# A change to a kernel

A Trainium2 kernel in raw Bass. Each change is traced through the code before it is run; then its result is given, and at the end why.

## The inputs

From the reference program:

~~~python
D_MODEL = 1024
BATCH = 1
SEQ = 256
DEPTH = 2
RMS_EPS = 1e-6
ROPE_THETA = 500000.0
Q_BLOCK = 128
A_HEADS = 8
A_KV_HEADS = 2
A_HEAD_DIM = 64
A_ROT = A_HEAD_DIM // 4
IDX_HEADS = 8
IDX_DIM = 32
IDX_ROT = IDX_DIM // 4
IDX_TOPK_MAX = 256
SC_W = 512
SC_KERNEL = 3
GM_W = 512
GM_GROUPS = 4
GM_GROUP_W = GM_W // GM_GROUPS
GM_CHUNK = 128
M_DINNER = 512
M_HEAD_DIM = 64
M_HEADS = M_DINNER // M_HEAD_DIM
M_GROUPS = 2
M_STATE = 64
M_CONV = 4
M_CHUNK = 128
M_BC = M_GROUPS * M_STATE
M_XBC = M_DINNER + 2 * M_BC
N_BRANCH = 4
BRANCH_W = 512
N_EXPERTS = 16
N_EXPERT_GROUPS = 4
EXPERTS_PER_GROUP = N_EXPERTS // N_EXPERT_GROUPS
TOP_K = 2
D_FF_EXPERT = 512
A_Q = A_HEADS * A_HEAD_DIM
A_KV = A_KV_HEADS * A_HEAD_DIM
IDX_Q = IDX_HEADS * IDX_DIM
IN_SPLITS = (A_Q, A_KV, A_KV, IDX_Q, IDX_DIM, IDX_HEADS,
             SC_W, SC_W, SC_W,
             2 * GM_W,
             M_DINNER, M_XBC, M_HEADS,
             N_BRANCH * D_MODEL)
IN_COLS = sum(IN_SPLITS)
~~~

The reference program's inputs, by name, type and shape:

~~~text
x: float32 [1, 256, 1024]
c: float32 [1, 1024]
positions: int32 [1, 256]
ada_w: float32 [2, 1024, 6144]
ada_b: float32 [2, 6144]
norm1_g: float32 [2, 1024]
w_in: float32 [2, 1024, 9008]
q_norm_g: float32 [2, 64]
k_norm_g: float32 [2, 64]
sc_conv_w: float32 [2, 3, 512]
g_v_norm_g: float32 [2, 512]
g_spatial_w: float32 [2, 4, 128, 128]
g_spatial_b: float32 [2, 4, 128]
m_conv_w: float32 [2, 4, 768]
m_conv_b: float32 [2, 768]
m_dt_bias: float32 [2, 8]
m_a_log: float32 [2, 8]
m_d: float32 [2, 8]
m_norm_g: float32 [2, 512]
w_branch: float32 [2, 4, 512, 1024]
w_out: float32 [2, 1024, 1024]
norm2_g: float32 [2, 1024]
router_w: float32 [1024, 16]
router_bias: float32 [16]
exp_w_gate: float32 [2, 16, 1024, 512]
exp_w_up: float32 [2, 16, 1024, 512]
exp_w_down: float32 [2, 16, 512, 1024]
~~~

## The kernel

This version passes the check below. Parts that the changes do not touch are left out, as marked.

~~~python
import math
from contextlib import ExitStack
import numpy as np
import concourse.bass as bass
from concourse import mybir
F32 = mybir.dt.float32
F32R = mybir.dt.float32r
I32 = mybir.dt.int32
ALU = mybir.AluOpType
ACT = mybir.ActivationFunctionType
AX_X = mybir.AxisListType.X
P = 128
D_MODEL, SEQ, DEPTH = 1024, 256, 2
TT = SEQ // P
KD = D_MODEL // P
W = 512
HK = KD // 2
EPS = 1e-6
ROPE_THETA = 500000.0
AH, AG, AD, AROT = 8, 2, 64, 16
IH, ID, IROT = 8, 32, 8
TOPK = 64
SC_K, M_K = 3, 4
GG, MH, MP, MG, MN = 4, 8, 64, 2, 64
NE, EG, EPG, FF = 16, 4, 4, 512
CT = W // P
NB = 4
CQ, CK, CV, CQI, CKI, CWI = 0, 512, 640, 768, 1024, 1056
CSB, CSC, CSX, CGU, CGV, CZ, CXBC, CDT, CG = 1064, 1576, 2088, 2600, 3112, 3624, 4136, 4904, 4912
SMALL = AG * AD * 2 + ID + IH + MH
BRANCH_ORDER = (1, 2, 0, 3)
PR = {}
PROWS = 0
for _name, _n in (("norm1", KD), ("norm2", KD), ("adab", 6 * KD), ("scw", SC_K * CT), ("gvg", CT),
                  ("mcw", M_K * 6), ("mcb", 6), ("mng", CT)):
    PR[_name] = PROWS
    PROWS += _n
BIG = 1e30
FILLS = 5 + AROT // 2 + NE + 4 + 3 * EG + 1
# ... lines 40 to 46 stand in the diff
UNITS += [("o0", 0), ("o1", 0), ("o0", 1), ("o1", 1)]
MOE0 = len(UNITS)
GATE0 = UNITS.index(("g10", 0))
SC0 = UNITS.index(("scc", 0))
PER_E = 6
UNITS_L = MOE0 + NE * PER_E
# ... lines 53 to 83 left out
    LAST_IN[_n] = None
LAST_IN[GATE0 + 1] = GATE0 - 2
# ... lines 86 to 101 stand in the diff
S_JOBS += ["scT", "states", "odT0", "odT1", "mT0", "mT1", "mT2", "mT3", "h2_0", "h2_1"]
S_JOBS += [f"rows{k}" for k in range(0, KD, 2)]
V_JOBS = ["h1_2", "h1_3", "wsT"]
V_JOBS += [f"lg{t}{i}" for t in range(TT) for i in range(4)]
V_JOBS += ["acs", "ab00", "ab01", "y0", "ab10", "ab11", "yoff", "y1", "mix0", "mix1"]
CHUNKS = [4, 5, 6, 7, 8, 9, 10, 11, 0, 1, 2, 3]
GATE_CHUNKS = 6
MOE_CHUNKS = len(CHUNKS) - GATE_CHUNKS
GATE_STEPS = [(i, j) for i in BRANCH_ORDER for j in range(2)]
SUM_OF_STEP = {2: "gate10", 3: "gate11", 4: "mod67", 6: "mod89"}
for _n, (_i, _j) in enumerate(GATE_STEPS):
    V_JOBS += [f"b{_i}{_j}{t}" for t in range(TT)] + ([SUM_OF_STEP[_n]] if _n in SUM_OF_STEP else [])
# ... lines 114 to 124 stand in the diff
def bcast(ap, axis, n):
    a = ap.unsqueeze(axis)
# ... lines 127 to 129 left out
def hybrid_trunk(nc, x, c, positions, ada_w, ada_b, norm1_g, w_in, q_norm_g, k_norm_g, sc_conv_w,
# ... lines 131 to 134 left out
    with ctx:
        place = {}
        def sb(name, shape, dt=F32):
            place[name] = (nc.sbuf_base + 31) // 32 * 32
            return ctx.enter_context(nc.sbuf_tensor(name, [P] + shape, dt))
        def part_of(whole, name, word, shape, dt=F32R):
            return nc.alloc_sbuf_tensor_at(name, [P] + shape, dt, offset=place[whole] + 4 * word)
        def sem(name):
            return ctx.enter_context(nc.semaphore(name))
        bank = ctx.enter_context(nc.psum_tensor("bank", [P, 8, W], F32))
        ring = sb("ring", [RING, HK, W])
        ada_buf = sb("ada_buf", [2, 2, W])
# ... lines 147 to 151 left out
        ada_acc = sb("ada_acc", [2, W])
        ident = sb("ident", [P])
        tri = sb("tri", [P])
        late = sb("late", [P])
        future = sb("future", [SEQ])
        ones = sb("ones", [P])
        invf = sb("invf", [AROT // 2])
        prow = sb("prow", [P])
        c_raw = sb("c_raw", [KD])
        mod_sum = sb("mod_sum", [2, 2 * KD])
        pcol = sb("pcol", [P])
        cact = sb("cact", [KD])
# ... lines 164 to 173 left out
        modc = sb("modc", [2, 2, KD])
        qk_score = sb("qk_score", [HK * W])
        qk = qk_score[:, 0:TT * (AH + AG) * AD].rearrange("p (t h d) -> p t h d", t=TT, d=AD)
# ... lines 177 to 182 left out
        qiT = sb("qiT", [2, SEQ])
# ... lines 184 to 186 left out
        xbc = sb("xbc", [6, SEQ + M_K - 1])
# ... lines 188 to 197 left out
        p_flat = P_sb[:, :, :].rearrange("p h s -> p (h s)")
        M_sb = p_flat[:, 0:1024].rearrange("p (h l) -> p h l", h=MH)
        y_sb = p_flat[:, 1024:2048].rearrange("p (t d) -> p t d", t=TT)
        xdt = p_flat[:, 2048:3072].rearrange("p (t d) -> p t d", t=TT)
# ... lines 202 to 209 stand in the diff
        oT = oT_gv[:, 0:NB * CT * SEQ].rearrange("p (i m s) -> p i m s", i=NB, m=CT)
        gv = oT_gv[:, NB * CT * SEQ:].rearrange("p (t d) -> p t d", t=TT)
        ada_sums = oT_gv[:, NB * CT * SEQ + TT * W - MOE_CHUNKS * W:]
        xbc_sc = sb("xbc_sc", [6 * SEQ + TT * MG * P])
# ... lines 214 to 217 left out
        zu = sb("zu", [TT * W + CT * SEQ])
        z_sb = zu[:, 0:TT * W].rearrange("p (t d) -> p t d", t=TT)
        rt = zu[:, 0:4 * TT * (AH + AG) * AROT // 2].rearrange(
            "p (i h f) -> p i h f", i=4, f=AROT // 2)
        prevd = sb("prevd", [W])
# ... lines 223 to 228 stand in the diff
        order = sb("order", [3, EG])
        row_id = sb("row_id", [ROWS])
# ... lines 231 to 235 left out
        w_low = part_of("ring", "w_low", 0, [RING, HK, W])
# ... lines 237 to 241 left out
        mixer_high = [early_high[n % HIGHS] if n < SC0 else sc_high[(n - SC0) % 2] if n < GATE0 else
# ... lines 243 to 269 left out
        slot_loaded = [sem(f"slot_loaded{s}") for s in range(RING)]
        units_read = sem("units_read")
# ... lines 272 to 278 stand in the diff
        s_ready, s_evac = sem("s_ready"), sem("s_evac")
        v_ready, v_evac = sem("v_ready"), sem("v_evac")
        consts, x_in, pos_in, rw_in = sem("consts"), sem("x_in"), sem("pos_in"), sem("rw_in")
        prow_in, wsraw_in, rows_in, gateb_in = sem("prow_in"), sem("wsraw_in"), sem("rows_in"), sem("gateb_in")
        dve_step, CTd_ready = sem("dve_step"), sem("CTd_ready")
        angles_ready, rope_ready = sem("angles_ready"), sem("rope_ready")
        pcol_ready, cact_ready = sem("pcol_ready"), sem("cact_ready")
        ss_ready, mean_ready, rs_ready = sem("ss_ready"), sem("mean_ready"), sem("rs_ready")
        xn_ready, modc_ready = sem("xn_ready"), sem("modc_ready")
# ... lines 288 to 300 left out
        sums_ready, gate2_ready = sem("sums_ready"), sem("gate2_ready")
# ... lines 302 to 310 left out
        columns_in = sem("columns_in")
        first_half_in, piece_rounded, piece_split = sem("first_half_in"), sem("piece_rounded"), sem("piece_split")
        w_rounded, w_split, w_split_pool = sem("w_rounded"), sem("w_split"), sem("w_split_pool")
# ... lines 314 to 318 left out
        mT_rounded = sem("mT_rounded")
        scoresT_in, scoresT_ready = sem("scoresT_in"), sem("scoresT_ready")
# ... lines 321 to 327 stand in the diff
            rows = (("norm1", norm1_g[layer]), ("norm2", norm2_g[layer]), ("adab", ada_b[layer]),
                    ("scw", sc_conv_w[layer].rearrange("k n -> (k n)")), ("gvg", g_v_norm_g[layer]),
                    ("mcw", m_conv_w[layer].rearrange("k n -> (k n)")), ("mcb", m_conv_b[layer]),
                    ("mng", m_norm_g[layer]))
            for name, src in rows:
                v = src.rearrange("(r j) -> r j", j=P)
                queue.dma_start(prow[PR[name]:PR[name] + v.shape[0], :], v).then_inc(prow_in, 16)
# ... lines 335 to 345 left out
        def _(sp):
            w_in_v = w_in.rearrange("l (k p) n -> l p k n", p=P)
            w_br_v = w_branch.rearrange("l b (k p) n -> l b p k n", p=P)
            w_a_v = w_branch.rearrange("l b (g k p) n -> l b g p k n", g=AG, p=AD)
            w_out_v = w_out.rearrange("l (k p) n -> l p k n", p=P)
            wg_v = exp_w_gate.rearrange("l e (k p) n -> (l e) p k n", p=P)
# ... lines 352 to 359 stand in the diff
                         allow_slow_non_contiguous=True).then_inc(pos_in, 16)
            sp.sem_inc(units_read, RING)
# ... lines 362 to 370 stand in the diff
                    dst = ring[:, s, :, :] if dst is None else dst
                    sp.dma_start(dst, src).then_inc(slot_loaded[s], 16)
                for n, (name, h) in enumerate(UNITS):
# ... lines 374 to 381 stand in the diff
                        load(n, w_in_v[l, :, ks, CXBC + W:CXBC + W + 256], ring[:, s, :, 256:512])
                    elif name == "B":
                        load(n, w_in_v[l, :, ks, CK:CK + 256], ring[:, s, :, 0:256])
# ... lines 385 to 391 left out
                    elif name[0:2] == "b0":
                        for g in range(AG):
                            load(n, w_a_v[l, 0, g, :, :, int(name[2]) * W:int(name[2]) * W + W],
                                 ring[AD * g:AD * g + AD, s, :, :])
                    elif name[0] == "b":
# ... lines 397 to 402 stand in the diff
                if l < DEPTH - 1:
                    sp.wait_ge(pcol_ready, l + 2)
                    load_rows(sp, l + 1)
                sp.wait_ge(group_ready, l + 1)
                sp.sem_inc(unit_turn, 1)
                for e in range(NE):
# ... lines 409 to 411 left out
                    if e == 0:
                        sp.wait_ge(units_read, l * UNITS_L + MOE0 + 1)
                        sp.dma_start(ring[:, 0, 0:2, :], wg_v[this, :, 0:2, :]).then_inc(first_half_in, 16)
# ... lines 415 to 431 left out
        def _(pool):
# ... lines 433 to 465 left out
            for l in range(DEPTH):
# ... lines 467 to 478 left out
                for n in range(POOL0, POOL1):
                    cols = columns_of(n)
# ... lines 481 to 496 left out
        def _(pe):
            mm, tr = nc.tensor.matmul, nc.tensor.transpose
# ... lines 499 to 507 left out
            for l in range(DEPTH):
# ... lines 509 to 512 left out
                def begin(kind, name):
                    assert JOBS[kind][done[kind]] == name, (name, JOBS[kind][done[kind]])
                    pe.wait_ge(EVAC[kind], l * NJ[kind] + done[kind] + 1)
                    done[kind] += 1
                    return pj(name) if kind == "proj" else ps(name)
# ... lines 518 to 526 left out
                def split_unit():
                    n = done["unit"]
                    done["unit"] += 1
                    return parts(n, n % RING)
# ... lines 531 to 535 left out
                def h_early(kk):
# ... lines 537 to 539 left out
                def tok_project(out2, w, h, c0, n, hs, shared=False, tiles=range(TT), ks=range(HK)):
                    for t in tiles:
                        for k in ks:
                            last = exact_mm(out2[t], [part[:, t * P:t * P + P] for part in hs(HK * h + k)],
                                            [part[:, k, c0:c0 + n] for part in w],
                                            h == 0 and k == 0 and not (shared and t), h == 1 and k == HK - 1)
                    return last
                def chan_project(b, w, h, c0, tiles, hs):
                    for m in tiles:
                        for k in range(HK):
                            last = exact_mm(b[:, m // 2, (m % 2) * SEQ:(m % 2) * SEQ + SEQ],
                                            [part[:, k, c0 + m * P:c0 + m * P + P] for part in w], hs(HK * h + k),
                                            h == 0 and k == 0 and m % 2 == 0, h == 1 and k == HK - 1)
                    return last
                def tok_job(name, n=W, hs=h_early):
                    b = begin("proj", name)
                    for h in range(2):
                        tok_project([b[:, t, 0:n] for t in range(TT)], split_unit(), h, 0, n, hs).then_inc(units_read, 1)
                def chan_job(name):
                    b = begin("proj", name)
                    for h in range(2):
                        chan_project(b, split_unit(), h, 0, range(CT), h_early).then_inc(units_read, 1)
                def modulate_transposes(norm):
                    for q in range(4):
# ... lines 564 to 568 left out
                        last.then_inc(s_ready if q < 2 else v_ready, 1)
                def mod_columns(name, n):
                    b = begin("v", name)
                    for i in range(2):
                        pe.wait_ge(acc_ready, l * GATE_CHUNKS + n + i + 2)
                        chunk_columns(b, 4 * i, ada_acc[:, (n + i) % 2, :]).then_inc(acc_used, 1)
                def mod_row(name, n):
                    b = begin("v", name)
                    pe.wait_ge(acc_ready, l * GATE_CHUNKS + n + 2)
                    mm(b[:, :], ones[:, :], ada_acc[:, n % 2, :], start=True, stop=True).then_inc(acc_used, 1)
# ... lines 579 to 592 stand in the diff
                if l > 0:
# ... lines 594 to 619 stand in the diff
                b = begin("s", "qiT")
                for g in range(2):
# ... lines 622 to 624 left out
                last.then_inc(s_ready, 1)
# ... lines 626 to 628 left out
                last.then_inc(s_ready, 1)
                chan_project(b_xbc, split_unit(), 1, 0, range(CT), h_early).then_inc(units_read, 1)
                def dots(t, g):
                    ns = (t + 1) * P
                    for u in range(2):
                        b = begin("s", f"dot{t}{g}{u}")
                        mm(b[:, 0:2 * ns].rearrange("p (h s) -> p h s", h=2), qiT[:, g, t * P:t * P + P],
                           kiTd[:, 2 * u:2 * u + 2, 0:ns], start=True, stop=True).then_inc(s_ready, 1)
                pe.wait_ge(s_evac, l * NSJ + S_JOBS.index("kiT") + 1 + 2)
# ... lines 638 to 640 left out
                tok_project(gv_out, split_unit(), 0, 0, W, h_early).then_inc(units_read, 1)
# ... lines 642 to 705 left out
                for i in range(4):
# ... lines 707 to 722 left out
                    for u in range(2):
                        pt = PT[:, (i + 4 * u) * 3 * P:(i + 4 * u + 1) * 3 * P]
                        mm(b[:, u * SEQ:u * SEQ + SEQ], v_sb[:, 0, :], pt[:, 0:SEQ], start=(u == 0), stop=False,
                           skip_group_check=True)
# ... lines 727 to 846 left out
                for t in range(TT):
# ... lines 848 to 850 left out
                    for k in range(KD):
                        if k % HK == 0:
                            pe.wait_ge(h2_split, l * 4 + 2 * t + k // HK + 1)
                        mm(b[0:2 * NE, ts], rw_parts[:, k, :], h2_high[:, k, ts], start=k == 0, stop=False,
                           skip_group_check=True)
                        last = mm(b[0:NE, ts], rw_parts[:, k, 0:NE], h_low[:, k, ts], start=False, stop=k == KD - 1,
                                  skip_group_check=True)
# ... lines 858 to 877 left out
                for k in range(KD):
                    b = begin("sv"[k % 2], f"rows{k}")
                    for n, (part, t) in enumerate(((xn_high, 0), (xn_high, 1), (xn_low, 0), (xn_low, 1))):
                        last = mm(b[:, 0:ROWS], part[:, t, k * P:k * P + P], pick[:, t, 0:ROWS], start=n == 0, stop=n == 3,
                                  skip_group_check=True)
                    last.then_inc(v_ready if k % 2 else s_ready, 1)
                def backs():
# ... lines 885 to 894 left out
                    for r in (1, 2, 3):
                        c0 = SEQ + EPG * (r - 1)
                        for t in range(TT):
                            last = mm(b[0:STAND[r], c0:c0 + EPG], pick[:, t, ROW_AT[r]:ROW_AT[r] + STAND[r]].bitcast(F32),
                                      rk[:, 96 + EPG * t:96 + EPG * t + EPG], start=t == 0, stop=t == TT - 1,
                                      skip_group_check=True)
# ... lines 901 to 944 left out
                def pair_half(b, n, h):
                    high, low = parts(MOE0 + n + h, (n + h) % RING)
                    for k in range(HK):
                        kk = HK * h + k
                        mm(bank[:, b, :], rows_parts[:, kk, LOW2:LOW2 + 2 * LAST_N], high[:, k, :], start=kk == 0, stop=False,
                           skip_group_check=True)
# ... lines 951 to 964 left out
                def rows_down(e):
# ... lines 966 to 972 left out
                    for j in range(2):
                        u = down_unit(e) + j
                        w = parts(MOE0 + u, u % RING)
                        for k in range(CT):
                            first, final = e % EPG == 0 and k == 0, e % EPG == EPG - 1 and k == CT - 1
                            if r == EG - 1:
                                mm(bank[:, 4 + j, :], hidT_pair[:, k, :], w[0][:, k, :], start=first, stop=False,
                                   skip_group_check=True)
# ... lines 981 to 1046 left out
        def _(act):
# ... lines 1048 to 1053 left out
            for l in range(DEPTH):
                seen = {"s": 0, "proj": 0}
# ... lines 1056 to 1065 left out
                def round_first_units():
                    act.wait_ge(units_read, l * UNITS_L + MOE0 + RING)
                    act.wait_ge(first_half_in, (l + 1) * 16)
                    high = w_high[high_at(0)]
                    for k in range(HK):
                        if k == 2:
                            act.wait_ge(slot_loaded[0], l * (16 * SLOT_L[0]) + 16 * (SLOT_MIX[0] + 1))
                        A(high[:, k, :], ring[:, 0, k, :], ACT.Copy).then_inc(
# ... lines 1074 to 1076 left out
                    act.wait_ge(slot_loaded[1], l * (16 * SLOT_L[1]) + 16 * (SLOT_MIX[1] + 1))
                    high = w_high[high_at(1)]
                    A(high[:, 0:2, :], ring[:, 1, 0:2, :], ACT.Copy).then_inc(piece_rounded, 1)
                    A(high[:, 2:, :], ring[:, 1, 2:, :], ACT.Copy).then_inc(w_rounded, 1)
                def round_mixer(n, layer=l):
                    cols = columns_of(n)
                    act.wait_ge(slot_loaded[n % RING], layer * (16 * SLOT_L[n % RING]) + 16 * LANDED[n])
                    if LAST_IN[n] is not None:
                        act.wait_ge(units_read, layer * UNITS_L + LAST_IN[n] + 1 + RING)
                    A(mixer_high[n][:, :, cols], ring[:, n % RING, :, cols], ACT.Copy).then_inc(w_rounded, 1)
                def round_after(name):
                    round_mixer(ROUND_AFTER[name])
# ... lines 1089 to 1101 stand in the diff
                def copy(dst, src):
                    return A(dst, src, ACT.Copy)
# ... lines 1104 to 1114 left out
                def first_statistics():
# ... lines 1116 to 1125 left out
                    A(merged[:, 0, :], x_sb[:, 0, :], ACT.Copy, scale=st[:, 2, 2:3]).then_inc(xn_ready, 1)
# ... lines 1127 to 1131 left out
                def second_norm(t):
                    root(2, t, half_mean, l * TT + t + 1)
                    act.wait_ge(rstd_ready, (2 * l + 1) * TT + t + 1)
                    A(merged[:, t, W:], x_sb[:, t, W:], ACT.Copy, scale=st[:, 2, 2 + t:3 + t]).then_inc(xn_ready, 1)
                def first_modulate():
                    def columns(b, k0):
                        for k in range(2):
                            last = A(hT[:, k0 + k, :], b[:, k * SEQ:k * SEQ + SEQ], ACT.Identity,
                                     scale=modc[:, 0, 0, k0 + k:k0 + k + 1], bias=modc[:, 0, 1, k0 + k:k0 + k + 1])
# ... lines 1141 to 1147 stand in the diff
                    act.wait_ge(h_odd, l * 2 + 1)
# ... lines 1149 to 1154 stand in the diff
                    rounded(4)
                    act.wait_ge(h_odd, l * 2 + 2)
                    act.sem_inc(v_evac, 2)
                    rounded(6)
                def round_normed(t):
                    act.wait_ge(xn_ready, l * 6 + 4 + 2 * t)
                    A(xn_high[:, t, :], merged[:, t, :], ACT.Copy).then_inc(xn_rounded, 1)
                def second_modulate(t):
                    act.wait_ge(modc_ready, l * 2 + 2)
                    b = job("s", f"h2_{t}")
                    for k in range(HK):
                        last = A(hT[:, k, t * P:t * P + P], b[:, k * P:k * P + P], ACT.Identity,
                                 scale=modc[:, 1, 0, k:k + 1], bias=modc[:, 1, 1, k:k + 1])
                    last.then_inc(s_evac, 1)
                if l == 0:
# ... lines 1170 to 1182 stand in the diff
                round_after("C")
                b = job("proj", "B")
                o = 2 * AG * AD
                copy(qik[:, :, IH, :], b[:, :, o:o + ID])
                copy(wdt[:, :, :], b[:, :, o + ID:o + ID + IH + MH])
                copy(v_sb[:, :, :], b[:, :, AG * AD:o])
# ... lines 1189 to 1200 stand in the diff
                A(st[:, 5, 0:16], st[:, 4, 0:16], ACT.Ln, bias=1.0)
                A(st[:, 7, 0:MH], mrow[:, 1, :], ACT.Exp).then_inc(dt_log, 1)
                round_mixer(9)
# ... lines 1204 to 1206 left out
                copy(qiT[:, :, :], b[:, :].rearrange("p (g s) -> p g s", g=2)).then_inc(s_evac, 1)
# ... lines 1208 to 1210 left out
                last.then_inc(s_evac, 1)
                b = job("proj", "xbc")
                copy(xbc[:, 0:4, M_K - 1:], b[:, :, :].rearrange("p b (m s) -> p (b m) s", m=2)
                     ).then_inc(proj_evac, 1)
                round_after("xbc")
                def relu(t, g):
                    ns = (t + 1) * P
                    for u in range(2):
# ... lines 1219 to 1222 left out
                        A(scratch[:, (n % 2) * W:(n % 2) * W + 2 * ns], b[:, 0:2 * ns], ACT.Relu).then_inc(s_evac, 1)
# ... lines 1224 to 1434 left out
        def _(dve):
            V = nc.vector
            count = [0]
            def step(ins):
                count[0] += 1
                return ins.then_inc(dve_step, 1)
            def settle():
                dve.wait_ge(dve_step, count[0])
            def arrive():
                count[0] += 1
                dve.sem_inc(dve_step, 1)
            for started in (pcol_ready, layer_done, dense_used, acc_ready, hid_made):
                dve.sem_inc(started, 1)
# ... lines 1448 to 1458 left out
                    else:
                        chain(ins)
# ... lines 1461 to 1487 stand in the diff
            settle()
            for i in range(2):
# ... lines 1490 to 1509 left out
                settle()
            step(V.tensor_scalar(ang[:, 1, :, :], ang[:, 1, :, :], math.pi / 2, None, ALU.add))
# ... lines 1512 to 1519 stand in the diff
            count[0] = 0
            for l in range(DEPTH):
                seen = [0]
                def job(name):
                    assert V_JOBS[seen[0]] == name, (name, V_JOBS[seen[0]])
                    seen[0] += 1
                    if name in BY_UNIT:
                        dve.wait_ge(units_read, l * UNITS_L + BY_UNIT[name] + 1 + RING)
                    elif name in BY_CHUNK:
                        dve.wait_ge(acc_used, l * GATE_CHUNKS + BY_CHUNK[name] + 1 + 2)
                    else:
                        dve.wait_ge(v_ready, l * NVR + V_PLAIN.index(name) + 1)
                    return ps(name)
                def evacuated():
                    dve.wait_ge(v_evac, l * NVJ + seen[0] + 2)
                def split_unit(n, slot, high, cols=slice(0, W), layer=l):
                    dve.wait_ge(w_rounded, layer * UNITS_L + n + 1)
                    V.tensor_tensor(w_low[:, slot, :, cols], ring[:, slot, :, cols], high[:, :, cols], ALU.subtract
                                    ).then_inc(w_split, 1)
                def split_mixer(n, layer=l):
                    split_unit(n, n % RING, mixer_high[n], columns_of(n), layer)
# ... lines 1541 to 1544 left out
                def mean(layer):
                    dve.wait_ge(ss_ready, layer + 1)
# ... lines 1547 to 1553 left out
                def mod_cols(norm, layer):
                    a0 = (0 if norm == 1 else 3) * KD
                    step(V.tensor_tensor(modc[:, norm - 1, 1, :], mod_sum[:, norm - 1, 0:KD], col("adab", a0, KD),
                                         ALU.add))
                    step(V.tensor_tensor(modc[:, norm - 1, 0, :], mod_sum[:, norm - 1, KD:], col("adab", a0 + KD, KD),
                                         ALU.add))
                    settle()
                    V.scalar_tensor_tensor(out=modc[:, norm - 1, 0, :], in0=modc[:, norm - 1, 0, :], scalar=1.0,
                                           in1=col(f"norm{norm}", 0, KD), op0=ALU.add, op1=ALU.mult
                                           ).then_inc(modc_ready, 1)
                    dve.wait_ge(modc_ready, layer * 2 + norm)
                def first_modulate(b, k0):
                    for k in range(2):
                        last = V.tensor_scalar(hT[:, k0 + k, :], b[:, k * SEQ:k * SEQ + SEQ],
# ... lines 1568 to 1575 stand in the diff
                    V.tensor_tensor(h_low[:, ks, :], hT[:, ks, :], h_high[:, ks, :], ALU.subtract).then_inc(h_split, 1)
                def second_modulate(t, ks=range(HK)):
                    b = job(f"h2_{2 + t}") if ks[0] == 0 else ps(f"h2_{2 + t}")
                    for k in ks:
                        kk = HK + k
                        last = V.tensor_scalar(hT[:, kk, t * P:t * P + P], b[:, k * P:k * P + P],
                                               modc[:, 1, 0, kk:kk + 1], modc[:, 1, 1, kk:kk + 1],
# ... lines 1583 to 1590 stand in the diff
                    dve.wait_ge(pcol_ready, layer + 2)
# ... lines 1592 to 1622 stand in the diff
                    cos = bcast(rope[:, 1, :, 0:AROT // 2:freq_step], 2, nh)
                    tmp = [rt[:, i, 0:TT * nh, 0:half].rearrange("p (t h) f -> p t h f", t=TT) for i in range(4)]
# ... lines 1625 to 1631 left out
                    if done is None:
                        step(last)
# ... lines 1634 to 1642 stand in the diff
                dve.wait_ge(rows_in, (l + 1) * (6 * 16))
                r16 = lambda i: st[:, i, 0:16].rearrange("p (t h) -> p t h", t=TT)
                step(V.tensor_tensor(r16(6), wdt[:, :, IH:], bcast(mrow[:, 0, :], 1, TT), ALU.add))
                step(V.tensor_scalar(wdt[:, :, 0:IH], wdt[:, :, 0:IH], float(np.float32(IH ** -0.5 * ID ** -0.5)),
                                     None, ALU.mult))
                settle()
# ... lines 1649 to 1657 stand in the diff
                step(V.tensor_tensor(sq, qk2, qk2, ALU.mult))
                settle()
# ... lines 1660 to 1801 left out
                scx = pj("scx").rearrange("p b (m s) -> p (b m) s", m=2)
# ... lines 1803 to 2310 left out
~~~

## The check

Each version is built for the chip and then run in the instruction-level simulator with its race detector on. The run must end, and the outputs must be finite and agree with the reference within bounds. A version can fail by a data race, a semaphore race, a deadlock, NaN or inf, wrong values, a read of memory that it has not written, or a refusal by the build. The simulator fills memory that was never written with NaN and refuses most reads of bytes that still belong to an earlier tile.

## Change 1, to the kernel above

~~~diff
--- before.py
+++ after.py
@@ -40,7 +40,8 @@
 TAKEN = -3e38
 RING = 6
 HIGHS = 3
-UNITS = [(n, h) for n in ("C", "B", "A", "xbc", "gv", "z", "gu", "scc", "scx", "scb") for h in range(2)]
+UNITS = [(n, h) for h in range(2) for n in ("C", "B", "A")]
+UNITS += [(n, h) for n in ("xbc", "gv", "z", "gu", "scc", "scx", "scb") for h in range(2)]
 for _i in BRANCH_ORDER:
     for _j in range(2):
         UNITS += [(f"g{_i}{_j}", 0), (f"g{_i}{_j}", 1), (f"b{_i}{_j}", 0)]
@@ -86,16 +87,17 @@
 POOL0, POOL1 = 11, 14
 N_POOL = POOL1 - POOL0
 N_DVE = UNITS_L - N_POOL
-ROUND_BEFORE = {"C": 3, "B": 5, "A": 7}
-ROUND_AFTER = {"C": 4, "B": 6, "A": 8, "xbc": 10, "gu": 15}
+ROUND_AFTER = {"C": 6, "B": 7, "A_1": 8, "xbc": 10, "gu": 15}
+FIRST_K = 2 * KD
+FIRST_AT = (PROWS, SMALL + 16)
 assert MOE0 % RING == 0 and PER_E == RING and RING % HIGHS == 0
 PARTS = [3 if n == "B" else 2 if n == "C" or n[:2] == "b0" else 1 for n, _ in UNITS]
 LANDED = [sum(PARTS[m] for m in range(n % RING, n + 1, RING)) for n in range(MOE0)]
 SLOT_MIX = [sum(PARTS[m] for m in range(s, MOE0, RING)) for s in range(RING)]
 SLOT_L = [SLOT_MIX[s] + NE for s in range(RING)]
-PROJ_JOBS = ["C", "B", "A", "xbc", "gv", "z", "gu", "scc", "scx", "scb"]
+PROJ_JOBS = ["C", "B", "xbc", "gv", "z", "gu", "scc", "scx", "scb"]
 PROJ_JOBS += [f"g{i}{j}" for i in BRANCH_ORDER for j in range(2)] + ["o0", "o1"]
-S_JOBS = ["h1_0", "h1_1", "qiT", "kiT"]
+S_JOBS = ["h1_0", "h1_1", "A_0", "A_1", "qiT", "kiT"]
 S_JOBS += [f"dot{t}{g}{u}" for t in range(TT) for g in range(2) for u in range(2)] + ["qT0", "qT1", "kT"]
 S_JOBS += ["xs0", "xs1", "Bt"]
 S_JOBS += [x for i in range(4) for x in (f"PT{i}a", f"PT{i}b", f"PV{i}")]
@@ -114,11 +116,13 @@
 V_JOBS += ["h2_2", "h2_3", "router", "count", "place"] + [f"rows{k}" for k in range(1, KD, 2)] + ["back12", "back3", "pad"]
 if len(V_JOBS) % 2:
     V_JOBS.remove("pad")
-assert len(PROJ_JOBS) % 2 == 0 and len(S_JOBS) % 2 == 0 and len(V_JOBS) % 2 == 0
+assert len(S_JOBS) % 2 == 0 and len(V_JOBS) % 2 == 0
 BY_UNIT = {f"b{i}{j}1": UNITS.index((f"b{i}{j}", 0)) for i in BRANCH_ORDER for j in range(2)}
 BY_CHUNK = {"gate10": 0, "gate11": 1, "mod67": 3, "mod89": 5}
 V_PLAIN = [n for n in V_JOBS if n not in BY_UNIT and n not in BY_CHUNK and n != "pad"]
 NVR = len(V_PLAIN)
+S_PLAIN = [n for n in S_JOBS if n not in ("A_0", "A_1")]
+NSR = len(S_PLAIN)
 NPJ, NSJ, NVJ = len(PROJ_JOBS), len(S_JOBS), len(V_JOBS)
 MOD_CHUNKS = 6 * D_MODEL // W
 ADA_0 = 4
@@ -202,8 +206,6 @@
         PT = sb("PT", [AH * 3 * P + 8])
         ada_place = [ada_buf[:, 0, :, :], ada_buf[:, 1, :, :]] + [
             PT[:, i * 2 * W:(i + 1) * 2 * W].rearrange("p (k n) -> p k n", k=2) for i in range(2)]
-        first_w = [ring[:, s, :, :].rearrange("p k n -> p (k n)") for s in range(RING)]
-        first_w += [ada_buf[:, :, :, :].rearrange("p i k n -> p (i k n)"), PT[:, 0:ADA_0 * W]]
         cx = xbc[:, :, :].rearrange("p m s -> p (m s)")[:, 0:CT * (SEQ + 2)].rearrange("p (m s) -> p m s", m=CT)
         scb = PT[:, CT * (2 * SEQ + 2):CT * (3 * SEQ + 2)].rearrange("p (m s) -> p m s", m=CT)
         oT_gv = sb("oT_gv", [NB * CT * SEQ + TT * W])
@@ -223,6 +225,13 @@
         scT = xbc_sc[:, 6 * SEQ:].rearrange("p (c g s) -> p c g s", c=TT, g=MG)
         uT = zu[:, TT * W:].rearrange("p (m s) -> p m s", m=CT)
         gsig = [qT.rearrange("p i s -> p (i s)").rearrange("p (t n) -> p t n", t=TT), gv]
+        in_two = lambda a: a.rearrange("p (i n) -> p i n", i=2)
+        first_w = [in_two(PT[:, 0:2 * W]), in_two(PT[:, 2 * W:4 * W]), ada_buf[:, 0, :, :], ada_buf[:, 1, :, :],
+                   in_two(zu[:, 0:2 * W]), in_two(zu[:, 2 * W:4 * W]),
+                   in_two(xbc_sc[:, 0:2 * W]), in_two(xbc_sc[:, 2 * W:4 * W])]
+        first_w += [ring[:, s, 2 * i:2 * i + 2, :] for s in range(3, RING) for i in range(2)]
+        first_w += [in_two(p_flat[:, 2 * W * i:2 * W * i + 2 * W]) for i in range(2)]
+        first_sums = [in_two(ada_sums[:, (MOE_CHUNKS - 2) * W:]), ada_acc[:, :, :]]
         rt1 = sb("rt1", [7, TT, NE])
         comb = sb("comb", [TT, NE])
         rank = sb("rank", [NE])
@@ -272,7 +281,8 @@
         unit_turn = sem("unit_turn")
         ada_loaded = [sem(f"ada_loaded{s}") for s in range(4)]
         ada_freed = sem("ada_freed")
-        first_loaded, first_used = [sem(f"first_loaded{k}") for k in range(KD)], sem("first_used")
+        first_loaded, first_used = [sem(f"first_loaded{i}") for i in range(FIRST_K)], sem("first_used")
+        half_modc = sem("half_modc")
         c_in = sem("c_in")
         acc_ready, acc_used = sem("acc_ready"), sem("acc_used")
         proj_evac = sem("proj_evac")
@@ -321,7 +331,6 @@
         o_rounded, o_split = sem("o_rounded"), sem("o_split")
         h_rounded, h_split = sem("h_rounded"), sem("h_split")
         h_even, h_odd, first_columns = sem("h_even"), sem("h_odd"), sem("first_columns")
-        start_rounded, start_split = sem("start_rounded"), sem("start_split")
         hid_made, hid_rounded = sem("hid_made"), sem("hid_rounded")
         layer_done, stored = sem("layer_done"), sem("stored")
         def load_rows(queue, layer):
@@ -352,8 +361,10 @@
             wu_v = exp_w_up.rearrange("l e (k p) n -> (l e) p k n", p=P)
             wd_v = exp_w_down.rearrange("l e (k p) n -> (l e) p k n", p=P)
             start = {"A": CQ, "xbc": CXBC, "gv": CGV, "z": CZ, "gu": CGU, "scc": CSC, "scx": CSX, "scb": CSB}
-            def load_first(k):
-                sp.dma_start(first_w[k], ada_w[0, k * P:k * P + P, 0:ADA_0 * W]).then_inc(first_loaded[k], 16)
+            def load_first(i):
+                h, k = i // KD, i % KD
+                src = ada_w[0, k * P:k * P + P, 0:ADA_0 * W].rearrange("p (i j n) -> p i j n", i=2, j=2)
+                sp.dma_start(first_w[i], src[:, :, h, :]).then_inc(first_loaded[i], 16)
             sp.dma_start(c_raw[:, :], c[0].rearrange("(k p) -> p k", p=P),
                          allow_slow_non_contiguous=True).then_inc(c_in, 16)
             sp.dma_start(pos_i[:, :], positions[0].rearrange("(t p) -> p t", p=P),
@@ -362,9 +373,7 @@
             for k in range(3):
                 load_first(k)
             sp.dma_start(x_sb[:, :, :], x[0].rearrange("(t p) d -> p t d", p=P)).then_inc(x_in, 16)
-            for k in range(3, KD):
-                load_first(k)
-            load_rows(sp, 0)
+            load_first(3)
             for l in range(DEPTH):
                 def load(n, src, dst=None):
                     s = n % RING
@@ -374,8 +383,8 @@
                     s = n % RING
                     ks = slice(HK * h, HK * h + HK)
                     sp.wait_ge(units_read, l * UNITS_L + n + 1)
-                    if l == 0 and n < RING:
-                        sp.wait_ge(first_used, n + 1)
+                    if l == 0 and 3 <= n < RING:
+                        sp.wait_ge(first_used, KD + 2 * (n - 2))
                     sp.sem_inc(unit_turn, 1)
                     if name == "C":
                         load(n, w_in_v[l, :, ks, CQI:CQI + 256], ring[:, s, :, 0:256])
@@ -397,6 +406,16 @@
                         load(n, w_br_v[l, int(name[1]), :, :, int(name[2]) * W:int(name[2]) * W + W])
                     else:
                         load(n, w_out_v[l, :, ks, int(name[1]) * W:int(name[1]) * W + W])
+                    if l == 0 and n == 0:
+                        load_rows(sp, 0)
+                        for i in range(4, KD):
+                            load_first(i)
+                    if l == 0 and n == 1:
+                        for i in range(KD, KD + 4):
+                            load_first(i)
+                    if l == 0 and n == 2:
+                        for i in range(KD + 4, FIRST_K):
+                            load_first(i)
                 def half(n, src):
                     sp.wait_ge(units_read, l * UNITS_L + MOE0 + n + 1)
                     load(n % RING, src)
@@ -579,14 +598,25 @@
                 def layer_columns(layer):
                     pe.wait_ge(prow_in, (layer + 1) * (8 * 16))
                     tr(bank[:, 3, 0:PROWS], prow[0:PROWS, :], ident[0:PROWS, 0:PROWS])
-                    if layer > 0:
-                        pe.wait_ge(sums_ready, layer + 1)
+                    pe.wait_ge(sums_ready, layer + 1)
                     for n in range(ADA_0):
-                        if layer == 0 and n % 2 == 0:
-                            pe.wait_ge(first_columns, n // 2 + 1)
                         c0 = (MOE_CHUNKS - ADA_0 + n) * W
                         last = chunk_columns(bank[:, 3, :], PROWS + 4 * n, ada_sums[:, c0:c0 + W])
                     last.then_inc(columns_in, 1)
+                def half_columns(h):
+                    if h == 0:
+                        pe.wait_ge(prow_in, 8 * 16)
+                        tr(bank[:, 3, 0:PROWS], prow[0:PROWS, :], ident[0:PROWS, 0:PROWS])
+                    for i in range(2):
+                        pe.wait_ge(first_columns, 2 * h + i + 1)
+                        for q in range(4):
+                            c = FIRST_AT[h] + 4 * i + q
+                            last = mm(bank[:, 3, c:c + 1], first_sums[h][:, i, q * P:q * P + P], ones[:, 0:1],
+                                      start=h == 0, stop=True, skip_group_check=h == 1)
+                    last.then_inc(columns_in, 1)
+                def busy_beside(n):
+                    for _ in range(n):
+                        mm(bank[:, 2, W - P:], ident[:, :], future[:, 0:P], start=False, stop=True, skip_group_check=True)
                 def busy(n):
                     for _ in range(n):
                         mm(bank[:, 2, 0:SEQ], ident[:, :], future[:, :], start=True, stop=True)
@@ -594,26 +624,38 @@
                     busy(6)
                     pe.wait_ge(x_tile, l * 4)
                 else:
-                    pe.wait_ge(first_used, 5)
+                    pe.wait_ge(first_used, 6)
                     busy(4)
                 pe.wait_ge(xn_ready, l * 6 + 2)
                 modulate_transposes(1)
                 if l == 0:
-                    layer_columns(0)
+                    half_columns(0)
                     busy(5)
                     pe.wait_ge(pcol_ready, 2)
                 else:
                     busy(2)
-                b = begin("proj", "C")
-                for h in range(2):
+                b_c, b_b = begin("proj", "C"), begin("proj", "B")
+                def c_half(h):
                     w = split_unit()
                     for k in (0, 2):
                         pe.wait_ge(h_split, l * 4 + 2 * h + k // 2 + 1)
-                        tok_project([b[:, 0, t * 256:t * 256 + 256] for t in range(TT)], w, h, 0, 256, h_early, True,
+                        tok_project([b_c[:, 0, t * 256:t * 256 + 256] for t in range(TT)], w, h, 0, 256, h_early, True,
                                     ks=range(k, k + 2))
-                    chan_project(b[:, 1:2, :], w, h, 256, range(2), h_early).then_inc(units_read, 1)
-                tok_job("B", SMALL)
-                tok_job("A")
+                    chan_project(b_c[:, 1:2, :], w, h, 256, range(2), h_early).then_inc(units_read, 1)
+                def b_half(h):
+                    tok_project([b_b[:, t, 0:SMALL] for t in range(TT)], split_unit(), h, 0, SMALL, h_early
+                                ).then_inc(units_read, 1)
+                c_half(0)
+                b_half(0)
+                b_a = [begin("s", f"A_{t}") for t in range(TT)]
+                tok_project(b_a, split_unit(), 0, 0, W, h_early).then_inc(units_read, 1)
+                if l == 0:
+                    busy_beside(8)
+                    half_columns(1)
+                    busy_beside(8)
+                c_half(1)
+                b_half(1)
+                tok_project(b_a, split_unit(), 1, 0, W, h_early).then_inc(units_read, 1)
                 b_xbc = begin("proj", "xbc")
                 chan_project(b_xbc, split_unit(), 0, 0, range(CT), h_early).then_inc(units_read, 1)
                 pe.wait_ge(idx_rope, l + 1)
@@ -1089,13 +1131,13 @@
                 def round_branch(i):
                     A(o_high[:, :, :], oT[:, i, :, :], ACT.Copy).then_inc(o_rounded, 1)
                 def job(kind, name):
-                    if name in ROUND_BEFORE:
-                        round_mixer(ROUND_BEFORE[name])
                     jobs = S_JOBS if kind == "s" else PROJ_JOBS
                     assert jobs[seen[kind]] == name, (name, jobs[seen[kind]])
                     seen[kind] += 1
-                    if kind == "s":
-                        act.wait_ge(s_ready, l * NSJ + seen[kind])
+                    if name in ("A_0", "A_1"):
+                        act.wait_ge(units_read, l * UNITS_L + UNITS.index(("A", 1)) + 1 + RING)
+                    elif kind == "s":
+                        act.wait_ge(s_ready, l * NSR + S_PLAIN.index(name) + 1)
                     else:
                         act.wait_ge(units_read, l * UNITS_L + UNITS.index((name, 1)) + 1 + RING)
                     return ps(name) if kind == "s" else pj(name)
@@ -1141,7 +1183,10 @@
                         last.then_inc(h_even, 1)
                     def rounded(k0):
                         A(h_high[:, k0:k0 + 2, :], hT[:, k0:k0 + 2, :], ACT.Copy).then_inc(h_rounded, 1)
-                    act.wait_ge(modc_ready, l * 2 + 1)
+                    if l == 0:
+                        act.wait_ge(half_modc, 1)
+                    else:
+                        act.wait_ge(modc_ready, l * 2 + 1)
                     columns(job("s", "h1_0"), 0)
                     act.wait_ge(h_even, l * 2 + 1)
                     rounded(0)
@@ -1149,6 +1194,10 @@
                     act.sem_inc(s_evac, 2)
                     seen["s"] += 1
                     rounded(2)
+                    if l == 0:
+                        round_mixer(1)
+                        round_mixer(2)
+                        act.wait_ge(modc_ready, 1)
                     act.wait_ge(v_ready, l * NVR + V_PLAIN.index("h1_2") + 1)
                     columns(ps("h1_2"), 4)
                     act.wait_ge(h_even, l * 2 + 2)
@@ -1170,13 +1219,13 @@
                     table(ACT.Sqrt, 0)
                 first_statistics()
                 if l == 0:
-                    act.wait_ge(slot_loaded[0], 16 * LANDED[0])
-                    for k in (0, 2):
-                        A(mixer_high[0][:, k:k + 2, :], ring[:, 0, k:k + 2, :], ACT.Copy).then_inc(
-                            w_rounded if k else start_rounded, 1)
+                    round_mixer(0)
                 first_modulate()
-                round_mixer(1)
-                round_mixer(2)
+                if l > 0:
+                    round_mixer(1)
+                    round_mixer(2)
+                for n in range(3, 6):
+                    round_mixer(n)
                 b = job("proj", "C")
                 copy(qik[:, :, 0:IH, :], b[:, 0, :].rearrange("p (t h d) -> p t h d", t=TT, d=ID))
                 copy(xbc[:, 4:6, M_K - 1:], b[:, 1, :].rearrange("p (m s) -> p m s", m=2)).then_inc(proj_evac, 1)
@@ -1189,12 +1238,11 @@
                 copy(qk[:, :, AH:AH + 2, :], b[:, :, 0:AG * AD].rearrange("p t (g d) -> p t g d", g=AG)
                      ).then_inc(proj_evac, 1)
                 round_after("B")
-                b = job("proj", "A")
                 for t in range(TT):
-                    last = copy(qk[:, t, 0:AH, :].rearrange("p (i g) d -> p i g d", g=AG),
-                                b[:, t, :].rearrange("p (g i d) -> p i g d", g=AG, i=4))
-                last.then_inc(proj_evac, 1)
-                round_after("A")
+                    b = job("s", f"A_{t}")
+                    copy(qk[:, t, 0:AH, :].rearrange("p (i g) d -> p i g d", g=AG),
+                         b.rearrange("p (g i d) -> p i g d", g=AG, i=4)).then_inc(s_evac, 1)
+                round_after("A_1")
                 act.wait_ge(dt_abs, l + 1)
                 A(st[:, 4, 0:16], st[:, 3, 0:16], ACT.Exp, scale=-1.0).then_inc(dt_exp, 1)
                 act.wait_ge(dt_exp, l + 1)
@@ -1461,27 +1509,27 @@
             def chain(ins):
                 step(ins)
                 settle()
-            def weigh_first(k):
-                acc = ada_sums[:, (MOE_CHUNKS - ADA_0) * W:]
-                dve.wait_ge(first_loaded[k], 16)
+            def weigh_first(i):
+                h, k = i // KD, i % KD
+                dve.wait_ge(first_loaded[i], 16)
+                if i == 0:
+                    dve.wait_ge(cact_ready, 1)
+                else:
+                    dve.wait_ge(first_used, i)
                 if k == 0:
-                    dve.wait_ge(cact_ready, 1)
-                    V.tensor_scalar(acc, first_w[0], cact[:, 0:1], None, ALU.mult).then_inc(first_used, 1)
+                    V.tensor_scalar(first_sums[h], first_w[i], cact[:, 0:1], None, ALU.mult).then_inc(first_used, 1)
+                elif k < KD - 1:
+                    V.scalar_tensor_tensor(out=first_sums[h], in0=first_w[i], scalar=cact[:, k:k + 1],
+                                           in1=first_sums[h], op0=ALU.mult, op1=ALU.add).then_inc(first_used, 1)
                 else:
-                    dve.wait_ge(first_used, k)
-                    V.scalar_tensor_tensor(out=acc, in0=first_w[k], scalar=cact[:, k:k + 1], in1=acc,
-                                           op0=ALU.mult, op1=ALU.add).then_inc(first_used, 1)
-            def weigh_last():
-                acc = ada_sums[:, (MOE_CHUNKS - ADA_0) * W:]
-                dve.wait_ge(first_loaded[KD - 1], 16)
-                dve.wait_ge(first_used, KD - 1)
-                for h in range(2):
-                    cols = slice(h * 2 * W, (h + 1) * 2 * W)
-                    V.scalar_tensor_tensor(out=acc[:, cols], in0=first_w[KD - 1][:, cols], scalar=cact[:, KD - 1:KD],
-                                           in1=acc[:, cols], op0=ALU.mult, op1=ALU.add).then_inc(first_columns, 1)
-                dve.wait_ge(first_columns, 2)
-                dve.sem_inc(first_used, 1)
-                dve.sem_inc(sums_ready, 1)
+                    for j in range(2):
+                        V.scalar_tensor_tensor(out=first_sums[h][:, j, :], in0=first_w[i][:, j, :],
+                                               scalar=cact[:, k:k + 1], in1=first_sums[h][:, j, :], op0=ALU.mult,
+                                               op1=ALU.add).then_inc(first_columns, 1)
+                    dve.wait_ge(first_columns, 2 * h + 2)
+                    dve.sem_inc(first_used, 1)
+                    if h == 1:
+                        dve.sem_inc(sums_ready, 1)
             dve.wait_ge(pos_in, 16)
             dve.wait_ge(consts, 5 + AROT // 2)
             step(V.tensor_copy(pos_f[:, :], pos_i[:, :]))
@@ -1512,8 +1560,8 @@
             settle()
             V.tensor_scalar(ang[:, :, :, :], ang[:, :, :, :], 3.1415925, -3.1415925, ALU.min, ALU.max
                             ).then_inc(angles_ready, 1)
-            for k in range(KD - 3):
-                weigh_first(k)
+            for i in range(3):
+                weigh_first(i)
             dve.wait_ge(consts, FILLS + 4)
             dve.wait_ge(rope_ready, 1)
             dve.sem_clear(dve_step)
@@ -1568,8 +1616,6 @@
                                                modc[:, 0, 0, k0 + k:k0 + k + 1], modc[:, 0, 1, k0 + k:k0 + k + 1],
                                                ALU.mult, ALU.add)
                     last.then_inc(h_odd, 1)
-                def split_start(ks):
-                    return V.tensor_tensor(w_low[:, 0, ks, :], ring[:, 0, ks, :], mixer_high[0][:, ks, :], ALU.subtract)
                 def split_first(q):
                     dve.wait_ge(h_rounded, l * 4 + q + 1)
                     ks = slice(2 * q, 2 * q + 2)
@@ -1583,8 +1629,22 @@
                                                ALU.mult, ALU.add)
                     if ks[-1] == HK - 1:
                         last.then_inc(v_evac, 1)
+                def take_half(h):
+                    dve.wait_ge(columns_in, h + 1)
+                    ks, ks2 = slice(4 * h, 4 * h + 4), slice(KD + 4 * h, KD + 4 * h + 4)
+                    sums = bank[:, 3, FIRST_AT[h]:FIRST_AT[h] + 8]
+                    if h == 0:
+                        V.tensor_copy(pcol[:, 0:PROWS], bank[:, 3, 0:PROWS]).then_inc(pcol_ready, 1)
+                        dve.wait_ge(pcol_ready, 2)
+                    step(V.tensor_tensor(modc[:, 0, 0, ks], sums[:, 4:8], pcol[:, PR["adab"] + KD + 4 * h:][:, 0:4], ALU.add))
+                    step(V.tensor_tensor(modc[:, 0, 1, ks], sums[:, 0:4], pcol[:, PR["adab"] + 4 * h:][:, 0:4], ALU.add))
+                    settle()
+                    V.scalar_tensor_tensor(out=modc[:, 0, 0, ks], in0=modc[:, 0, 0, ks], scalar=1.0,
+                                           in1=pcol[:, PR["norm1"] + 4 * h:][:, 0:4], op0=ALU.add, op1=ALU.mult
+                                           ).then_inc(modc_ready if h else half_modc, 1)
+                    dve.wait_ge(modc_ready if h else half_modc, 1)
                 def take_columns(layer):
-                    dve.wait_ge(columns_in, layer + 1)
+                    dve.wait_ge(columns_in, layer + 2)
                     step(V.tensor_copy(mod_sum[:, 0, :], bank[:, 3, PROWS:PROWS + 2 * KD]))
                     V.tensor_copy(pcol[:, 0:PROWS], bank[:, 3, 0:PROWS]).then_inc(pcol_ready, 1)
                     settle()
@@ -1592,31 +1652,38 @@
                     mod_cols(1, layer)
                 if l == 0:
                     mean(0)
-                    weigh_first(KD - 3)
+                    weigh_first(3)
                 rstd(1, 0)
                 rstd(1, 1)
                 V.tensor_scalar(merged[:, 1, :], x_sb[:, 1, :], st[:, 2, 3:4], None, ALU.mult).then_inc(xn_ready, 1)
                 if l == 0:
-                    weigh_first(KD - 2)
-                    weigh_last()
-                    dve.wait_ge(start_rounded, 1)
-                    split_start(slice(0, 2)).then_inc(start_split, 1)
-                    take_columns(0)
-                dve.wait_ge(s_ready, l * NSJ + S_JOBS.index("h1_1") + 1)
+                    weigh_first(4)
+                    weigh_first(5)
+                    split_mixer(0)
+                    weigh_first(6)
+                    weigh_first(7)
+                    take_half(0)
+                dve.wait_ge(s_ready, l * NSR + S_PLAIN.index("h1_1") + 1)
                 first_modulate(ps("h1_1"), 2)
-                if l == 0:
-                    dve.wait_ge(w_rounded, 1)
-                    split_start(slice(2, HK)).then_inc(start_split, 1)
-                    dve.wait_ge(start_split, 2)
-                    dve.sem_inc(w_split, 1)
                 split_first(0)
                 split_first(1)
+                if l == 0:
+                    weigh_first(KD)
+                    weigh_first(KD + 1)
+                    split_mixer(1)
+                    weigh_first(KD + 2)
+                    weigh_first(KD + 3)
+                    split_mixer(2)
+                    for i in range(KD + 4, FIRST_K):
+                        weigh_first(i)
+                    take_half(1)
                 seen[0] += 1
                 first_modulate(job("h1_3"), 6)
                 split_first(2)
                 split_first(3)
-                split_mixer(1)
-                split_mixer(2)
+                if l > 0:
+                    split_mixer(1)
+                    split_mixer(2)
                 def rotate(v, nh, half, freq_step, done):
                     x1, x2 = v[:, :, :, 0:half], v[:, :, :, half:2 * half]
                     sin = bcast(rope[:, 0, :, 0:AROT // 2:freq_step], 2, nh)
@@ -1634,9 +1701,8 @@
                         settle()
                     else:
                         last.then_inc(done, 1)
-                split_mixer(3)
-                split_mixer(4)
-                split_mixer(5)
+                for n in range(3, 7):
+                    split_mixer(n)
                 dve.wait_ge(proj_evac, l * NPJ + 2 + 2)
                 rotate(qik[:, :, :, :], IH + 1, IROT // 2, 2, None)
                 V.tensor_copy(kirep[:, :, :, :], bcast(qik[:, :, IH, :], 2, 4)).then_inc(idx_rope, 1)
@@ -1649,9 +1715,8 @@
                 step(V.tensor_scalar(st[:, 3, 0:16], st[:, 6, 0:16], -1.0, None, ALU.mult))
                 settle()
                 V.tensor_tensor(st[:, 3, 0:16], st[:, 3, 0:16], st[:, 6, 0:16], ALU.max).then_inc(dt_abs, 1)
-                split_mixer(6)
                 split_mixer(7)
-                dve.wait_ge(proj_evac, l * NPJ + 3 + 2)
+                dve.wait_ge(s_evac, l * NSJ + S_JOBS.index("A_1") + 1 + 2)
                 NQ = TT * (AH + AG)
                 qk2 = qk[:, :, :, :].rearrange("p t h d -> p (t h) d")
                 sq = scratch[:, 0:NQ * AD].rearrange("p (h d) -> p h d", d=AD)
~~~

### Trace

1. The hunks in order.
- `UNITS` becomes C0, B0, A0, C1, B1, A1, then the rest.
- `ROUND_BEFORE` goes. `ROUND_AFTER`, `FIRST_K`=16 and `FIRST_AT` are set. A moves from the proj jobs to the s jobs `A_0`, `A_1`.
- `S_PLAIN` and `NSR` appear, and the proj parity assert goes.
- `first_w` becomes sixteen [P,2,W] pieces in PT, ada_buf, zu, xbc_sc, ring slots 3 to 5 and p_flat. `first_sums` is in the ada_sums tail and ada_acc.
- Sixteen `first_loaded` semaphores and `half_modc` appear. `start_rounded` and `start_split` go.
- SP splits and interleaves the first loads.
- PE gets `half_columns`, `busy_beside`, `c_half` and `b_half`.
- ACT gets a new s count, new rounding order and A evacuation from s banks.
- DVE gets `weigh_first(i)`, `take_half`, a new split order and an s_evac wait before q/k.

2. Piece shapes. Pieces have 2*W = 1024 words. PT has 3080 words and lends 0:2048. zu has 1024+1024 = 2048. xbc_sc has 1536+512 = 2048. p_flat already has views to 3072 and lends 0:2048. A ring slot of [4,512] gives two. The count is 2+2+2+2+6+2 = 16. The DMA source `"p (i j n) -> p i j n"` with i=2, j=2 gives n=512, and `src[:, :, h, :]` is [P,2,512]. Shapes agree.

3. Do the halves carry the right columns? Columns 0:1024 are shift and 1024:2048 are scale, so i selects shift or scale and h selects k = 4h..4h+3. `half_columns` writes at `FIRST_AT[h] + 4 * i + q`. `take_half` adds `sums[:, 4:8]` to adab KD+4h for scale and `sums[:, 0:4]` to adab 4h for shift, then applies norm1 at 4h. This matches `mod_cols`. `ks2` is unused.

4. Counting `first_used`. Pieces 0..6 add one each. Piece 7 adds two to `first_columns`, waits for 2, and adds one, making 8. Piece 8 waits for 8; piece 15 waits for 15, then for `first_columns` 4, and makes 16. SP waits `KD + 2 * (n - 2)`: n=3 waits 10 (pieces 8, 9 in slot 3), n=4 waits 12 (slot 4), n=5 waits 14 (slot 5). Each weight load follows the last read of its slot.

5. Can the start deadlock? SP issues pieces 0..3, unit 0, rows, pieces 4..7, unit 1, pieces 8..11, unit 2 and pieces 12..15 without needing any unit to be consumed. DVE weighs to 5, giving PE its `first_used` 6, then runs `split_mixer(0)`, which needs `w_rounded` 1. ACT gives that by `round_mixer(0)` after its statistics, which need only earlier DVE work. PE's `half_columns(0)` needs `first_columns` 2 from piece 7, and DVE then waits `columns_in` 1. No cycle.

6. Second half. DVE needs `w_rounded` 2 and 3; ACT performs rounds 1 and 2 before `act.wait_ge(modc_ready, 1)`. PE needs the three splits for C0, B0, A0, then `first_columns` 3 and 4. DVE issues those splits before `take_half(1)`. The suspected cycle closes there.

7. Bank 3 is shared by `half_columns` and B if pair 1 is banks 2 and 3, as the `SMALL + 16` offset suggests; `pj` is left out. SMALL = 256+32+8+8 = 304, so the second columns are 320..327, clear of B's 0..303. B's t=1 opening matmul clears the bank's written bits. The eight later writes use `start=h == 0`, False here, so each new column is overwritten and B's bits survive. By the Trainium skill's PSUM page a start there would have cleared B's bits. `busy_beside` uses bank 2 columns 384..511, also start False, outside B. It accumulates `future` sixteen times; its fill value is in a left-out line, and nobody reads the result.

8. Does DVE read bank 3 while PE writes it? For h=0, `pcol_ready` 2 comes before the sums are read, so that wait alone is too early. PE then writes only pair 0 in `c_half(0)`, which waits `h_split` 1 and 2. Those come from DVE after `settle()` and the `half_modc` wait, so `b_half(0)` is ordered. For h=1, PE follows with `busy_beside` in bank 2, then `c_half(1)` waits `h_split` 3, behind `take_half(1)` in full. `b_half(1)` follows. The PSUM collision suspicion closes in both halves.

9. Does ACT read modc while DVE writes it? ACT reads k 0 and 1 after `half_modc`; DVE writes 4..7. Reads of 4..7 follow `modc_ready` 1. `columns_in` reaches 2 for layer 0 and 3 for layer 1, matching `layer + 2`; `sums_ready` still rises once for layer 0.

10. s counters. PE's A halves signal `units_read`, not `s_ready`. ACT waits for unit 5 there, and otherwise uses `l * NSR + S_PLAIN.index(name) + 1`. Evacuations: initial 2, h1 adds 2, A adds 2, so DVE's A_1 wait of 3+1+2 = 6 is exact. qiT, index 4, waits 5: A_0 is gone. Left-out users of `s_ready` cannot be checked.

11. Unit order and highs. Rounds 3, 4, 5 wait for C0, B0, A0, if the left-out `LAST_IN` rule is distance three. Round 6 follows C's evacuation and waits for unit 3; round 7 waits for unit 4; round 8 for unit 5. DVE splits 3..6, serves idx_rope and dt_abs, then splits 7. PE reads unit 6 before waiting idx_rope and unit 7 after. No cycle.

12. NPJ is now 19. Does layer 1's C enter banks still holding o1? Its begin waits 20, which leaves the last evacuation unproved. However, C follows `x_tile` and `xn_ready` of layer 1, whose x comes through layer 0's MoE and therefore through the output projection. Within a layer adjacent jobs still alternate: xbc waits 3 (C gone), gv waits 4 (B gone).

13. Borrowed memory. zu's `rt` is first written by `rotate`, after all weighing on DVE. `first_sums[1]` is ada_acc; PE's reads end before `columns_in` 2, for which DVE waits. The gate chunk accumulation is left out. The placement of `early_high` is left out too, so a clash with p_flat pieces 14 and 15 cannot be excluded or shown.

14. Weighing. No fault follows from the printed lines. The riskiest access is DVE's read of bank 3 at 320..327 beside an open B accumulation, closed by `pe.wait_ge(h_split, l * 4 + 2 * h + k // 2 + 1)` ahead of `b_half(1)`. Remaining doubt lies in left-out counters and buffer aliases, a race first among them. The forecast is a pass.

Verdict before the run: it passes the check (chance of passing: 71 in 100).

### Result

The version passed the check.

## Why change 1 passed

A near version failed with a data race:

~~~text
PsumBankConflict: PSUM bank conflict (core 0): DVE READ(bank) and the earlier PE WRITE(bank) both use PSUM bank 3, partitions 0-31, and nothing orders them: the earlier instruction is PE instruction #154 and engine DVE is only synchronized with PE instructions through #146.
Prior Instruction I-1818 :  PE Matmult out=[dt.float32@bank_set+1920:[[4096, 128], [1, 128]]] in=[dt.float32@future_set:[[256, 128], [1, 128]], dt.float32@ident_set:[[128, 128], [1, 128]]] start_tensor_calc=False stop_tensor_calc=True tile_size=(128, 128) tile_position=(0, 0) 
[cut]
~~~

From that version to this one:

~~~diff
--- before.py
+++ after.py
@@ -617,5 +617,5 @@
                 def busy_beside(n):
                     for _ in range(n):
-                        mm(bank[:, 3, W - P:], ident[:, :], future[:, 0:P], start=False, stop=True, skip_group_check=True)
+                        mm(bank[:, 2, W - P:], ident[:, :], future[:, 0:P], start=False, stop=True, skip_group_check=True)
                 def busy(n):
                     for _ in range(n):
~~~

The easiest place to break is the second `busy_beside(8)`. PE issues it straight after `half_columns(1)` raises `columns_in`, with no wait. That increment releases DVE into `take_half(1)`, which reads bank 3 at columns 320..327. The two streams therefore run unordered, and `bank[:, 2, W - P:]` keeps PE out of bank 3 meanwhile. PE's next bank 3 writes are in `b_half(1)`, behind `c_half(1)`. Its wait for `h_split` 3 is raised by `split_first(2)`, after `take_half(1)`.

The near version put the same matmuls in bank 3. The printed output offset 1920 is 3*512 + 384. DVE was synchronized through #146 and the clash was #154, eight instructions later. So #146 is likely the last matmul of `half_columns(1)` and #154 the last of the eight; the DVE read, likely a `tensor_tensor` add in `take_half(1)`, is not named.

Columns 384..511 and 320..327 are disjoint, yet this is still a conflict. The rule comes from the message and from the Trainium skill's PSUM page: two engines must be ordered per bank and quadrant, not per address. `start=False` in bank 2 also leaves B's written bits alone there, and columns 384..511 lie outside B's 0..303.

On a chip. No chip run of this version is shown, and a pass in the simulator leaves that open.

The trace in hindsight. The forecast was right. Step 8 decided it: PE follows with `busy_beside` in bank 2, then waits `h_split` 3. Step 14 credited only the wait ahead of `b_half(1)`, although the bank index in `busy_beside` is what keeps the unwaited matmuls apart.

Step 10's "qiT, index 4, waits 5" is PE's wait on `s_evac`, which counts `A_0` and `A_1` too. `S_PLAIN` drops both `A_0` and `A_1`, so in ACT's wait on `s_ready` qiT has index 2 and waits for 3 in layer 0.

Steps 11 and 13 rested on left-out lines (`LAST_IN`, `early_high`, later counters), as step 7 did for the bank pair. The message's offset confirms only that `bank` index 3 starts at 1536. The pass settles those aliases and counters for the simulator's run only.

To carry over. To carry over: when filler matmuls are placed after a PE increment that releases a DVE read of PSUM, check that their bank or quadrant differs from the one being read until PE has waited for an increment attached to that read or to a later DVE compute instruction; disjoint columns of the same bank and quadrant do not separate the engines.
